# A change to a kernel

A Trainium2 kernel in Tile. Each change is traced through the code before it is run; then its result is given, and at the end why.

## The inputs

From the reference program:

~~~python
D_MODEL = 1024
BATCH = 1
SEQ = 256
DEPTH = 2
HEAD_DIM = 64
BRANCH_WIDTH = D_MODEL
N_BRANCH = 3
SSM_INNER = BRANCH_WIDTH
SSM_HEAD_DIM = 64
SSM_HEADS = SSM_INNER // SSM_HEAD_DIM
SSM_GROUPS = 4
SSM_HEADS_PER_GROUP = SSM_HEADS // SSM_GROUPS
SSM_STATE = 128
SSM_CONV_DIM = SSM_INNER + 2 * SSM_GROUPS * SSM_STATE
CONV_WIDTH = 4
SSD_CHUNK = 128
SWA_HEADS = BRANCH_WIDTH // HEAD_DIM
SWA_KV_HEADS = 4
SWA_GROUP = SWA_HEADS // SWA_KV_HEADS
SWA_WINDOW = 128
SWA_BLOCK = 128
FOX_HEADS = BRANCH_WIDTH // HEAD_DIM
FOX_BLOCK = 128
ROPE_THETA = 10000.0
NORM_EPS = 1e-6
IN_SIZES = (SSM_CONV_DIM, SSM_INNER, SSM_HEADS,
            SWA_HEADS * HEAD_DIM, SWA_KV_HEADS * HEAD_DIM, SWA_KV_HEADS * HEAD_DIM, BRANCH_WIDTH,
            FOX_HEADS * HEAD_DIM, FOX_HEADS * HEAD_DIM, FOX_HEADS * HEAD_DIM, FOX_HEADS, BRANCH_WIDTH,
            N_BRANCH * D_MODEL)
N_IN = sum(IN_SIZES)
DEPTH_2 = 1
MEM_LEN = 256
SSM_WIDTH = 512
SSM_GROUP = 16
SSM_STATE_2 = 64
def setup_inputs(seed=0):
    out = dict(first_inputs(seed))
    for name, value in second_inputs(seed + 1).items():
        if name != "x":
            out[name + "_2"] = value
    return out
def setup_inputs(seed=0):
    import zlib
    import numpy as np
    out = dict(_drawn_inputs(seed))
    spreads = {}
    factors = {'sinks': 3.731,
     'g_mem_2': 8.0,
     'lam_re_2': 64.0,
     'log_dt_2': 173.504,
     'c_im_2': 28.816,
     'g_q_2': 26.126,
     'g_k_2': 35.378,
     'g_qm_2': 6.594,
     'g_km_2': 7.961,
     'b_group_2': 52.976,
     'b_expert_2': 36.951,
     'lam_im_2': 8.0,
     'b_re_2': 8.0,
     'b_im_2': 8.0,
     'c_re_2': 8.0,
     'w_glu_2': 4.385,
     'g_ffn_2': 6.909}
    for name, (base, spread) in spreads.items():
        noise = np.random.default_rng([zlib.crc32(name.encode()), seed]).standard_normal(out[name].shape)
        drawn = base * np.exp(spread * noise) if base else spread * noise
        out[name] = __import__('jax').numpy.asarray(drawn.astype(out[name].dtype))
    for name, factor in factors.items():
        out[name] = (out[name] * factor).astype(out[name].dtype)
    return out
~~~

## The kernel

This version passes the check below. Parts that the changes do not touch are left out, as marked.

~~~python
import math
from contextlib import ExitStack, contextmanager
import numpy as np
import concourse.bass as bass
import concourse.tile as tile
from concourse import mybir
from concourse._compat import with_exitstack
import concourse._compat as _compat
def _warn_once_fixed(msg, *args, **kwargs):
    kwargs.pop("level", None)
_compat.warn_once_per_call_stack = _warn_once_fixed
_compat.log.warn_once_per_call_stack = _warn_once_fixed
# ... lines 13 to 20 left out
OP = mybir.AluOpType
AX = mybir.AxisListType
# ... lines 23 to 34 left out
OFF1 = {}
# ... lines 36 to 39 left out
    OFF1[_n] = _o
    _o += _s
def host_consts():
# ... lines 43 to 45 left out
    masks = np.zeros((3, 128, 128), np.float32)
# ... lines 47 to 98 left out
def tile_model(ctx: ExitStack, tc: tile.TileContext, I: dict, out: bass.AP):
    nc = tc.nc
    V, S, G, T = nc.vector, nc.scalar, nc.gpsimd, nc.tensor
    const = ctx.enter_context(tc.tile_pool(name="const", bufs=1))
    wp = ctx.enter_context(tc.tile_pool(name="wp", bufs=2))
    psum = ctx.enter_context(tc.tile_pool(name="psum", bufs=1, space=PS))
# ... lines 105 to 112 left out
    def wtile(shape, dt, name, bufs=2):
        return (scope[0] if name in common else scope[-1]).tile(shape, dt, name=name, bufs=bufs)
    @contextmanager
    def scoped(name):
        with tc.tile_pool(name=name, bufs=2) as p:
# ... lines 118 to 120 left out
    def mm(o, l, r, start, stop):
        T.matmul(o, l, r, start=start, stop=stop)
    x = const.tile([128, 2, 1024], F32, name="x")
    ident = const.tile([128, 128], F32, name="ident")
# ... lines 125 to 132 left out
    ident_r = const.tile([128, 128], F32R, name="ident_r")
# ... lines 134 to 139 left out
    def late_consts():
        S.copy(ident_r, ident)
        V.tensor_add(sel_r, ident[:, 0:64], ident[:, 64:128])
        S.mul(negsel_r, sel_r.bitcast(F32), -1.0)
        nc.sync.dma_start(rsign, I["c_rsign"])
        masks = wtile([128, 3, 128], F32, name="th")
        nc.sync.dma_start(masks, I["c_masks"].rearrange("m p n -> p m n"))
        S.copy(mask_r[:, 0, :], masks[:, 0, :])
        S.copy(mask_r[:, 1, :], masks[:, 1, :])
        S.copy(mask_r[:, 2, :], masks[:, 0, :])
        S.copy(mask_r[:, 3, :], masks[:, 2, :])
# ... lines 151 to 173 left out
    def wsplit(raw, n):
        scount[0] += 1
        hi, lo = (f() for f in halves[scount[0] % len(halves)])
        S.copy(hi[:, :, :n], raw[:, :, :n])
        (G if share[0] and scount[0] % share[0] == 0 else V).tensor_sub(
            lo[:, :, :n], raw[:, :, :n], hi[:, :, :n].bitcast(F32))
        return hi, lo
    def packed(ps, raw, xT):
        hi, lo = (w.rearrange("p a (b n) -> p (a b) n", b=4) for w in wsplit(raw, 512))
        for K in range(8):
            xh, xl = xT[K // 4]
            mm(ps, hi[:, K, :], xh[:, K % 4, :], K == 0, False)
            mm(ps, lo[:, K, :], xh[:, K % 4, :], False, False)
            mm(ps, hi[:, K, :], xl[:, K % 4, :], False, K == 7)
    def proj_tok(xT, src, c0, n, evict, KT=8):
        hv = wload(src, c0, n, KT)
        ps = [psum.tile([128, 512], F32, name="proj", bufs=3) for _ in range(2)]
        for i, (hi, lo) in enumerate(hv):
            for t in range(2):
                tt = slice(t * 128, t * 128 + 128)
                for j in range(2):
                    K = 2 * i + j
                    xh, xl = xT[K // 4]
                    k = K % 4
                    mm(ps[t][:, :n], xh[:, k, tt], hi[:, j, :n], K == 0, False)
                    mm(ps[t][:, :n], xh[:, k, tt], lo[:, j, :n], False, False)
                    mm(ps[t][:, :n], xl[:, k, tt], hi[:, j, :n], False, K == KT - 1)
        for t in range(2):
            evict(t, ps[t][:, :n])
    def proj_fm(xT, src, c0, n, evict, KT=8):
        for b0 in range(0, n // 128, 2):
            ps = [psum.tile([128, 512], F32, name="proj", bufs=3) for _ in range(2)]
            for k0 in range(0, KT, 4):
                hi, lo = (w.rearrange("p a (b n) -> p (a b) n", n=256)
                          for w in wpiece4(src, k0, c0 + b0 * 128))
                xh, xl = xT[k0 // 4]
                for b in range(2):
                    cs = slice(b * 128, b * 128 + 128)
                    for k in range(4):
                        mm(ps[b][:, :256], hi[:, k, cs], xh[:, k, :], k0 + k == 0, False)
                        mm(ps[b][:, :256], lo[:, k, cs], xh[:, k, :], False, False)
                        mm(ps[b][:, :256], hi[:, k, cs], xl[:, k, :], False, k0 + k == KT - 1)
            for b in range(2):
                evict(b0 + b, ps[b][:, :256])
# ... lines 218 to 221 left out
    def unit(claim=False, dt=F32):
        u = act.tile([128, 1024], dt, name="u", bufs=16)
        if claim:
            G.memset(u[:, 0:1].bitcast(F32), 0.0)
        return u
    def merged_tiles():
        return [unit(), unit()]
    def tsplit(src, t, half, scale=1.0):
        hi, lo = half
        tt = slice(t * 128, t * 128 + 128)
        ps = psum.tile([128, 4, 128], F32, name="tp", bufs=2)
        for b in range(4):
            T.transpose(ps[:, b, :], src[:, b * 128:(b + 1) * 128], ident)
        S.activation(hi[:, :, tt], ps, AF.Copy, scale=scale)
        V.scalar_tensor_tensor(lo[:, :, tt], ps, scale, hi[:, :, tt].bitcast(F32), op0=OP.mult, op1=OP.subtract)
    def rstd_of(ss, n, width, eps=EPS):
# ... lines 238 to 240 left out
        G.tensor_tensor(r2[:, :n], r[:, :n], neghalf[:, :n], op=OP.pow)
        return r2
    def norm_rows(xt, w_ap, dst):
        ss = wtile([128, 1], F32, name="ss")
        S.activation(dst, xt, AF.Square, accum_out=ss)
# ... lines 246 to 251 left out
    def normT(src, w_ap, wb=None):
        if wb is None:
            wb = load_row(w_ap, 1024)
        pair = [half_pair(), half_pair()]
        for t in range(2):
            h = unit()
# ... lines 258 to 263 left out
        S.activation(th, ps, AF.Tanh, scale=0.5)
        V.scalar_tensor_tensor(th, th, 1.0, ps, op0=OP.add, op1=OP.mult)
        V.tensor_mul(dst, dst, th)
    def run_steps(order, steps, usual):
        for step in order.split():
            step, _, k = step.partition("/")
            name, *arg = step.split(",")
# ... lines 271 to 308 stand in the diff
                               lsum[:, :nh, None].to_broadcast([128, nh, 512 // nh]), op0=OP.mult, op1=OP.mult)
    def layer(l):
        W = I["w_in"][l]
        if l == 0:
            with tc.high_priority(100000):
                xT = normT(x, None, row0)
            late_consts()
        else:
            xT = normT(x, I["norm_w"][l])
        Rs = RT = negA = cw = None
        def a_steps():
# ... lines 320 to 322 left out
            G.memset(wdf, 0.0)
# ... lines 324 to 328 left out
            for i, nme in enumerate(("dt", "cf")):
                nc.sync.dma_start(w16[:, i], W[:, OFF1[nme]:OFF1[nme] + 16].rearrange("(k p) n -> p k n", p=128))
            for c, nme, bias in rows:
                V.tensor_copy(wdv[:, :, c:c + 16], w16[:, nme == "cf"])
                nc.sync.dma_start(pb[c:c + 16, 0:1], I[bias][l].rearrange("(p o) -> p o", o=1))
# ... lines 334 to 336 left out
            S.activation(pb[:, 1:2], pb[:, 1:2], AF.Exp)
            V.tensor_mul(pb[:, 1:2], pb[:, 1:2], rsign[:, 1:2])
            dps = psum.tile([128, 512], F32, name="proj", bufs=3)
            packed(dps[:, :256], wdf, xT)
# ... lines 341 to 344 left out
            S.activation(a_, dps[:, :256], AF.Abs, bias=pb[:, 0:1])
            S.activation(a_, a_, AF.Exp, scale=-1.0)
# ... lines 347 to 357 left out
            V.tensor_tensor_scan(R, rsign[:, 2:3].to_broadcast([128, 256]), s_, 0.0, op0=OP.mult, op1=OP.add)
            Rs = wtile([128, 256], F32R, name="Rs", bufs=1)
            S.copy(Rs, R)
            V.tensor_sub(Rs[64:128], R[64:128], Rs[64:128].bitcast(F32))
            tp = psum.tile([128, 4, 128], F32, name="tp", bufs=2)
            for t in range(2):
                T.transpose(tp[:, t, :], R[:, t * 128:(t + 1) * 128], ident)
# ... lines 365 to 368 left out
        def a_conv():
# ... lines 370 to 372 left out
            V.memset(cr, 0.0)
            nc.sync.dma_start(cr[0:64], I["conv_w"][l].rearrange("j (b p) -> (j b) p", p=128))
            nc.sync.dma_start(cr[64:80], I["conv_b"][l].rearrange("(b p) -> b p", p=128))
            tp = psum.tile([128, 4, 128], F32, name="tp", bufs=2)
            T.transpose(tp[:, 0, :], cr, ident)
            V.tensor_scalar(cw, tp[:, 0, 0:80].rearrange("p (j b) -> p j b", j=5), 0.5, None, op0=OP.mult)
# ... lines 379 to 396 stand in the diff
        def c_v(c):
            vc[c] = halves2("")
            proj_tok(xT, W, OFF1["cv"] + 512 * c, 512, ev_copy(vc[c]))
        def c_att(g, t):
            if t == 0:
                yc[g] = halves2("claim")
            nS, nh = 128 * (t + 1), 4 // (t + 1)
            pv = psum.tile([128, 512], F32, name="pv", bufs=1)
            lsum = wtile([128, 8], F32, name="lsum")
# ... lines 406 to 417 stand in the diff
                j = 4 * c + b
                a = wtile([128, 256], F32, name="cva")
                S.activation(a, ps, AF.Identity, scale=cw[:, 3, j:j + 1], bias=cw[:, 4, j:j + 1])
                for d in range(1, 4):
                    V.scalar_tensor_tensor(a[:, d:], ps[:, :256 - d], cw[:, 3 - d, j:j + 1], a[:, d:],
                                           op0=OP.mult, op1=OP.add)
                th = wtile([128, 256], F32, name="cvt")
                S.activation(th, a, AF.Tanh)
                V.scalar_tensor_tensor(xs[c][:, b, :], th, 1.0, a, op0=OP.add, op1=OP.mult)
            return f
        def a_x(c):
            xs[c] = unit().rearrange("p (j s) -> p j s", j=4)
            proj_fm(xT, W, OFF1["xbc"] + 512 * c, 512, ev_xbc(c))
        def a_dt(c):
            if "ds" not in Q:
                Q["ds"] = wtile([128, 16], F32, name="dsk")
                nc.sync.dma_start(Q["ds"], bcast_rows(I["d_skip"][l], 16))
            xdt[c], ys[c] = halves2(""), halves2("")
            for t in range(2):
                tp = psum.tile([128, 4, 128], F32, name="tp", bufs=2)
                for j in range(4):
                    T.transpose(tp[:, j, :], xs[c][:, j, t * 128:t * 128 + 128], ident)
                tpv = tp.rearrange("p a (h d) -> p (a h) d", d=64)
                for dst, f in ((xdt, RT[:, t, 16 + 8 * c:24 + 8 * c]), (ys, Q["ds"][:, 8 * c:8 * c + 8])):
                    V.tensor_tensor(dst[c][:, t].rearrange("p (h d) -> p h d", h=8), tpv,
                                    f[:, :, None].to_broadcast([128, 8, 64]), op=OP.mult)
        def a_ssd(c, t):
            if t == 0:
                Q["cbt"] = []
                for g in (2 * c, 2 * c + 1):
                    ps = psum.tile([128, 512], F32, name="sc", bufs=2)
                    mm(ps[:, 0:256], xs[2][:, g, 0:128], xs[3][:, g, :], True, True)
                    mm(ps[:, 256:384], xs[2][:, g, 128:256], xs[3][:, g, 128:256], True, True)
                    cb = wtile([128, 384], F32, name="cbt")
                    S.copy(cb, ps[:, :384])
                    Q["cbt"].append(cb)
            pv = psum.tile([128, 512], F32, name="pv", bufs=1)
            nh = 4 // (t + 1)
            for h0 in range(8 * c, 8 * c + 8, nh):
                ps = psum.tile([128, 512], F32, name="sc", bufs=2)
                pw = ps.rearrange("p (h b l) -> p h b l", h=nh, b=t + 1)
                M = wtile([128, 512], F32, name="P", bufs=2)
                Mv = M.rearrange("p (h b l) -> p h b l", h=nh, b=t + 1)
                for i in range(nh):
                    h = h0 + i
                    rhs = Rs[:, None, t * 128:t * 128 + 128].to_broadcast([128, t + 1, 128])
                    mm(pw[:, i], sel_r[:, h:h + 1].to_broadcast([128, 128]), rhs, i == 0, False)
                mm(pw[:, :, t], ident_r, upper_r[:, None, :].to_broadcast([128, nh, 128]), False, True)
                for i in range(nh):
                    for b in range(t + 1):
                        S.activation(Mv[:, i, b], pw[:, i, b], AF.Exp, bias=negA[:, b, h0 + i:h0 + i + 1])
                cb = Q["cbt"][(h0 - 8 * c) // 4].rearrange("p (b l) -> p b l", b=3)
                E = G if knob[0] and (h0 // nh) % knob[0] == knob[0] - 1 else V
                if t == 0:
                    E.tensor_tensor(Mv[:, :, 0], Mv[:, :, 0], cb[:, 0:1].to_broadcast([128, nh, 128]), op=OP.mult)
                else:
                    E.tensor_tensor(Mv, Mv, cb[:, None, 1:3].to_broadcast([128, nh, 2, 128]), op=OP.mult)
                for i in range(nh):
                    hs = slice((h0 + i - 8 * c) * 64, (h0 + i - 8 * c) * 64 + 64)
                    for b in range(t + 1):
                        mm(pv[:, hs], Mv[:, i, b], xdt[c][:, b, hs], b == 0, b == t)
            V.tensor_add(ys[c][:, t], ys[c][:, t], pv)
        def post_a(c, t):
# ... lines 481 to 483 left out
            for g in range(2):
                S.activation(sq[:, g * 256:(g + 1) * 256], y[:, g * 256:(g + 1) * 256], AF.Square,
                             accum_out=ss[:, g:g + 1])
            r = rstd_of(ss, 2, 4 * 256)
            V.tensor_scalar(r[:, :2], r[:, :2], 0.5, None, op0=OP.mult)
            for g in range(2):
                gs = slice(g * 256, g * 256 + 256)
                V.scalar_tensor_tensor(y[:, gs], y[:, gs], r[:, g:g + 1],
                                       Q["nw"][:, c * 512 + g * 256:c * 512 + g * 256 + 256], op0=OP.mult, op1=OP.mult)
        def b_q(c):
            if not qb:
                qb.update({t: unit() for t in range(2)})
            proj_tok(xT, W, OFF1["bq"] + 512 * c, 512,
                     lambda t, ps: S.mul(qb[t][:, 512 * c:512 * c + 512], ps, 0.125))
        def b_kv():
            Q["kv"] = halves2("")
            proj_tok(xT, W, OFF1["bk"], 512, ev_copy(Q["kv"], S.copy))
        def rope(dst, src, t, nh):
            c = rope_t[:, t, 0, None, :].to_broadcast([128, nh, 32])
            s = rope_t[:, t, 1, None, :].to_broadcast([128, nh, 32])
# ... lines 504 to 506 left out
            E = G if knob[0] else V
            E.tensor_mul(dst[:, :, 0:32], x1, c)
            E.tensor_mul(uv, x2, s)
            E.tensor_sub(dst[:, :, 0:32], dst[:, :, 0:32], uv)
            E.tensor_mul(dst[:, :, 32:64], x2, c)
            E.tensor_mul(uv, x1, s)
# ... lines 513 to 521 stand in the diff
            tt = slice(t * 128, t * 128 + 128)
            qr = unit()
            rope(qr.rearrange("p (h d) -> p h d", h=16), qb[t].rearrange("p (h d) -> p h d", h=16), t, 16)
            kr = wtile([128, 4, 2, 64], F32, name="kr", bufs=1)
            rope(kr[:, :, 0, :], Q["kv"][:, t, 0:256].rearrange("p (h d) -> p h d", h=4), t, 4)
            V.tensor_copy(kr[:, :, 1, :], kr[:, :, 0, :])
            for c in range(2):
                tp = psum.tile([128, 4, 128], F32, name="tp", bufs=2)
                for j in range(4):
                    T.transpose(tp[:, j, :], qr[:, (4 * c + j) * 128:(4 * c + j + 1) * 128], ident)
                S.copy(Q["qT"][c][:, :, tt], tp)
# ... lines 533 to 540 stand in the diff
            sk, kT, qT = Q["sk"], Q["kT"], Q["qT"]
            nS, nh = 128 * (t + 1), 4 // (t + 1)
            pv = psum.tile([128, 512], F32, name="pv", bufs=1)
            lsum = wtile([128, 8], F32, name="lsum")
            def masks(o):
# ... lines 546 to 558 stand in the diff
            if i not in zp:
                zp[i] = [half_pair(), half_pair()]
                if i == 0:
                    Q["nw"] = load_row(I["ssm_norm_w"][l], 1024)
            y = ybr[i][c]
            proj_tok(xT, W, OFF1["abc"[i] + "z"] + 512 * c, 512, lambda t, ps: mul_silu2(y[:, t], ps))
# ... lines 565 to 568 left out
        def gate(i, c):
# ... lines 570 to 574 left out
            proj_tok(xT, W, OFF1["gates"] + 1024 * i + 512 * c, 512, ev_g)
        def pr(i, c):
            if "m" not in Q:
                Q["m"] = merged_tiles()
            cs, gt, first = slice(512 * c, 512 * c + 512), gts[i, c], ("m", c) not in Q
            E = G if knob[0] else V
            Q["m", c] = True
            def ev_p(t, ps):
                m = Q["m"][t][:, cs]
                if first:
# ... lines 585 to 589 left out
        steps = dict(dt=a_steps, cw=a_conv, ck=c_k, cq=c_q, cv=c_v, ca=c_att, ax=a_x, ad=a_dt, as_=a_ssd, bq=b_q, bk=b_kv, br=b_rope, ba=b_att,
                     z=z, g=gate, p=pr)
        run_steps(ORDER1[l], steps, SH1)
        merged = Q["m"]
# ... lines 594 to 598 left out
    def layer_out(l, pair):
        for c in range(2):
            cs = slice(512 * c, 512 * c + 512)
            proj_tok(pair, I["w_out"][l], 512 * c, 512,
                     lambda t, ps: V.tensor_add(x[:, t, cs], x[:, t, cs], ps))
    def sin_args():
        arg = unit()[:, 0:592]
# ... lines 606 to 611 left out
        V.tensor_tensor(ang.rearrange("p (t d) -> p t d", t=2), inv[:, None, :].to_broadcast([128, 2, 32]),
                        pf[:, :, None].to_broadcast([128, 2, 32]), op=OP.mult)
# ... lines 614 to 627 left out
        V.tensor_copy(rows[64:80, :].rearrange("p (a n) -> p a n", a=2), ld[64:80, :, None].to_broadcast([16, 2, 64]))
        tp = psum.tile([128, 4, 128], F32, name="tp", bufs=2)
        T.transpose(tp[:, 0, :], rows, ident)
# ... lines 631 to 646 left out
        for k, step in enumerate((1, 16)):
            G.iota(tsm[:, k], pattern=[[step, 16]], base=0, channel_multiplier=0,
                   allow_small_or_imprecise_dtypes=True)
        w = unit()
# ... lines 651 to 653 left out
        tb = tsm[:, :, None, :].to_broadcast(full)
        def times(dst, src):
            V.tensor_tensor(dst.rearrange("p (k j t) -> p k j t", k=2, j=16), tb,
                            src[:, None, :, None].to_broadcast(full), op=OP.mult)
# ... lines 658 to 665 left out
        V.tensor_scalar(av, av, TWO_PI, None, op0=OP.mult)
# ... lines 667 to 670 left out
        S.activation(cs[:, 256:848], arg, AF.Sin, scale=-1.0, bias=half_pi)
# ... lines 672 to 682 left out
        V.tensor_scalar(t3, t1, 127.0, 8388608.0, op0=OP.add, op1=OP.mult)
# ... lines 684 to 686 left out
        V.scalar_tensor_tensor(dst, t2, 1.0, t3.bitcast(F32), op0=OP.add, op1=OP.mult)
# ... lines 688 to 710 left out
    class S5:
# ... lines 712 to 748 left out
                tp = psum.tile([128, 4, 128], F32, name="tp", bufs=2)
# ... lines 750 to 755 left out
            tp = psum.tile([128, 4, 128], F32, name="tp", bufs=2)
# ... lines 757 to 781 left out
            bu = psum.tile([128, 512], F32, name="sc", bufs=2)
# ... lines 783 to 801 left out
            ps = psum.tile([128, 512], F32, name="pv", bufs=1)
# ... lines 803 to 817 left out
        def glu(self):
# ... lines 819 to 826 left out
            proj_fm([self.hp], I["w_glu_2"][0], 0, 512, ev, KT=4)
            return op_
    def rms_heads(src, nh, hd, grow, dst):
# ... lines 830 to 834 left out
        if hd == 128:
            for h in range(nh):
                S.activation(sq[:, h * hd:(h + 1) * hd], sv[:, h], AF.Square, accum_out=ss[:, h:h + 1])
# ... lines 838 to 840 left out
        else:
            S.activation(sq[:, :n], src, AF.Square)
            V.tensor_reduce(ss[:, :nh], sq[:, :n].rearrange("p (h d) -> p h d", h=nh), axis=AX.X, op=OP.add)
            rs = rstd_of(ss[:, :nh], nh, hd)
            V.tensor_tensor(dv, sv, rs[:, :nh, None].to_broadcast([128, nh, hd]), op=OP.mult)
        V.tensor_tensor(dv, dv, grow[:, None, :].to_broadcast([128, nh, hd]), op=OP.mult)
    def rope2(dst, src, cs, t, nh):
        c, s = (cs[:, k + 512 + 32 * t:k + 544 + 32 * t][:, None, :].to_broadcast([128, nh, 32]) for k in (256, 848))
# ... lines 849 to 857 left out
    def unit_row(ap):
        w = unit()
        nc.sync.dma_start(w, bcast_rows(ap, 1024))
        return w
    def mem_norm():
        mt = [unit(), unit()]
# ... lines 864 to 867 left out
        for t in range(2):
            h = unit()
# ... lines 870 to 873 left out
    def mem_kv(pair):
        kmT = unit().rearrange("p (j s) -> p j s", j=4)
        vm = unit().rearrange("p (t d) -> p t d", t=2)
        gk = load_row(I["g_km_2"][0], 128, name="gkm", bufs=1)
        def ev(t, ps):
            k = wtile([128, 512], F32, name="P")
            rms_heads(ps, 4, 128, gk, k)
            tp = psum.tile([128, 4, 128], F32, name="tp", bufs=2)
            for j in range(4):
                T.transpose(tp[:, j, :], k[:, j * 128:j * 128 + 128], ident)
            S.copy(kmT[:, :, t * 128:t * 128 + 128], tp)
        proj_tok(pair, I["w_mem_kv_2"][0], 0, 512, ev)
        proj_tok(pair, I["w_mem_kv_2"][0], 512, 512, lambda t, ps: S.copy(vm[:, t], ps))
        return kmT, vm
    def final_norm(wb):
        for t in range(2):
            h = unit()
            ss = wtile([128, 1], F32, name="ss")
            S.activation(h, x[:, t], AF.Square, accum_out=ss)
            r = rstd_of(ss, 1, 1024)
            V.scalar_tensor_tensor(x[:, t], x[:, t], r[:, 0:1], wb, op0=OP.mult, op1=OP.mult)
    def block2(pair=None):
        W = I["w_in_2"][0]
        mpair = xT = kmT = vm = u_fm = s5 = wm = wf = par = None
        def memory_norm():
            nonlocal mpair, wf
            mpair = mem_norm()
            if pair is not None:
# ... lines 902 to 911 left out
        def finish_layer():
            if pair is not None:
                layer_out(1, pair)
                final_norm(wf)
        def normed():
            nonlocal xT
            xT = normT(x, None, wm)
        def memory_kv():
            nonlocal kmT, vm
            kmT, vm = mem_kv(mpair)
        def inputs():
            nonlocal u_fm
            u_fm = unit().rearrange("p (q s) -> p q s", q=4)
            proj_fm(xT, W, OFF2["u"], 512, lambda b, ps: S.copy(u_fm[:, b, :], ps))
            s5.start(u_fm)
        gq = load_row(I["g_q_2"][0], 64, name="gq", bufs=1)
        V.tensor_scalar(gq, gq, 0.125, None, op0=OP.mult)
# ... lines 929 to 932 left out
        selm = {}
        qr, qT, iT, kT, vk = [], None, None, None, ()
        vd = wtile([128, 2, 64], F32, name="vd", bufs=1)
        wi = wtile([128, 2, 4], F32, name="wi", bufs=1)
        def ev_kv(t, ps):
# ... lines 938 to 942 left out
            S.copy(vd[:, t], ps[:, 64:128])
# ... lines 944 to 947 left out
            S.copy(kin, ps[:, 384:448])
# ... lines 949 to 951 left out
            S.mul(wi[:, t], ps[:, 448:452], 0.5)
        def ev_q(t, ps):
            qn = wtile([128, 512], F32, name="P")
            rms_heads(ps, 8, 64, gq, qn)
            rope2(qr[t][:, 0:512].rearrange("p (h d) -> p h d", h=8), qn.rearrange("p (h d) -> p h d", h=8), par[0], t, 8)
        def keys():
            nonlocal iT, kT
# ... lines 959 to 965 stand in the diff
                tp = psum.tile([128, 4, 128], F32, name="tp", bufs=2)
# ... lines 967 to 975 stand in the diff
            proj_tok(xT, W, OFF2["q"], 512, ev_q)
            for t in range(2):
                tp = psum.tile([128, 4, 128], F32, name="tp", bufs=2)
                for j in range(4):
                    T.transpose(tp[:, j, :], qr[t][:, j * 128:j * 128 + 128], ident)
                S.copy(qT[:, :, t * 128:t * 128 + 128], tp)
        def positions():
            nonlocal vk
            sb = unit(True)
# ... lines 985 to 988 left out
            kh, kl, valid, isc = (sb[:, 256 * k:256 * k + 256] for k in range(4))
# ... lines 990 to 997 left out
            V.tensor_scalar(tq[:, 1], pq, 4095, None, op0=OP.bitwise_and)
            V.tensor_copy(qf, tq)
            vk = kh, kl, valid, isc, qf
        def select(t):
            kh, kl, valid, isc, qf = vk
# ... lines 1003 to 1022 stand in the diff
            V.tensor_add(isc, isc, neg)
            m8 = wtile([128, 8], F32, name="m8")
            for r in range(8):
                V.max(m8, isc)
                V.match_replace(isc, m8, isc, -3e38)
            V.scalar_tensor_tensor(isc, isc, -3e38, valid, op0=OP.is_equal, op1=OP.mult)
            sm = wtile([128, 256], F32R, name="selm")
            V.tensor_scalar(sm, isc, -NEG, NEG, op0=OP.mult, op1=OP.add)
            selm[t] = sm
        def dsa(t):
            if t == 0:
                R["dsa"] = half_pair()
            yd = unit()[:, 0:512]
# ... lines 1036 to 1046 stand in the diff
            R["qmT"] = qmT = unit().rearrange("p (j s) -> p j s", j=4)
            def ev_qm(t, ps):
                k = wtile([128, 512], F32, name="P")
                rms_heads(ps, 4, 128, gqm, k)
                tp = psum.tile([128, 4, 128], F32, name="tp", bufs=2)
                for j in range(4):
                    T.transpose(tp[:, j, :], k[:, j * 128:j * 128 + 128], ident)
                S.copy(qmT[:, :, t * 128:t * 128 + 128], tp)
            proj_tok(xT, W, OFF2["qm"], 512, ev_qm)
        def memory(t):
            if t == 0:
                R["mem"] = half_pair()
            qmT = R["qmT"]
            ym = unit()[:, 0:512]
            pv = psum.tile([128, 512], F32, name="pv", bufs=1)
            lsum = wtile([128, 8], F32, name="lsum")
# ... lines 1063 to 1070 stand in the diff
            R["gate", i, c] = gt = unit().rearrange("p (t d) -> p t d", t=2)
            proj_tok(xT, W, OFF2["gates"] + 1024 * i + 512 * c, 512,
                     lambda t, ps: S.activation(gt[:, t], ps, AF.Tanh, scale=0.5))
        def up(i, c):
            name, w = (("ssm", "w_up_ssm_2"), ("dsa", "w_up_dsa_2"), ("mem", "w_up_mem_2"))[i]
            gt = R["gate", i, c]
# ... lines 1077 to 1079 left out
            cs_ = slice(512 * c, 512 * c + 512)
            def ev_p(t, ps):
                if i == 2:
                    V.scalar_tensor_tensor(merged[t][:, cs_], gt[:, t], 1.0, ps, op0=OP.add, op1=OP.mult)
                else:
                    V.scalar_tensor_tensor(gt[:, t], gt[:, t], 1.0, ps, op0=OP.add, op1=OP.mult)
                    (G if i == 1 else V).tensor_add(merged[t][:, cs_], merged[t][:, cs_], gt[:, t])
# ... lines 1087 to 1089 left out
        def ahead(n):
            for _ in range(n):
# ... lines 1092 to 1103 left out
        for c in range(2):
            cs_ = slice(512 * c, 512 * c + 512)
# ... lines 1106 to 1109 left out
    kinds = dict(w=lambda: flat(wp.tile([128, 2, 512], F32, name="wraw", bufs=RAW)),
                 h=lambda: flat(wp.tile([128, 2, 512], F32, name="whi", bufs=WHI)),
                 l=lambda: flat(wp.tile([128, 2, 512], F32, name="wlo", bufs=WLO)),
                 T=lambda: flat(act.tile([128, 4, 256], F32, name="Thi", bufs=4)),
# ... lines 1114 to 1116 left out
                 b=lambda: const.tile([128, 1024], F32, name="rowb", bufs=1), u=unit)
    def ring():
        n = turns[0]
        turns[0] += 1
        if n < len(RING):
            w = kinds[RING[n]]()
            slots.append(w)
# ... lines 1124 to 1130 left out
    def fetch():
# ... lines 1132 to 1143 left out
        last.append(d)
        fetched.append(((nme, e, i), w))
# ... lines 1146 to 1151 left out
    def first_max(v, n, wts, oh, mx):
        r = v.shape[1]
        V.tensor_reduce(mx, v, axis=AX.X, op=OP.max)
        V.tensor_tensor(oh, v, mx[:, :, None].to_broadcast([128, r, n]), op=OP.is_equal)
        V.tensor_tensor(oh, oh, wts[:, None, :n].to_broadcast([128, r, n]), op=OP.mult)
        cm = wtile([128, 8], F32, name="fm_c")[:, :r]
        V.tensor_reduce(cm, oh, axis=AX.X, op=OP.max)
        V.tensor_tensor(oh, oh, cm[:, :, None].to_broadcast([128, r, n]), op=OP.is_equal)
    def runit(claim=False):
        return unit(claim, F32R)
    def router_weights():
        wr = unit()[:, 0:288].rearrange("p (k n) -> p k n", k=8)
# ... lines 1164 to 1167 left out
        V.tensor_tensor(wr, wr, g[:, :, None].to_broadcast([128, 8, 36]), op=OP.mult)
        wrs = runit()[:, 0:576].rearrange("p (k n) -> p k n", k=8)
        S.copy(wrs[:, :, 0:36], wr)
# ... lines 1171 to 1177 left out
    def moe(router):
# ... lines 1179 to 1181 left out
        S.copy(upper, upper_f)
        ones = wtile([128, 128], F32R, name="ones", bufs=1)
        V.tensor_scalar(ones, upper_f, 0.0, 1.0, op0=OP.mult, op1=OP.add)
        id2 = wtile([128, 36], F32, name="id2", bufs=1)
        V.tensor_add(id2, ident[:, 0:36], ident[:, 36:72])
# ... lines 1187 to 1191 left out
        for e in range(8):
            G.memset(wts[:, e:e + 1], float(8 - e))
# ... lines 1194 to 1199 left out
        b_ = lambda v, n: v[:, :, None].to_broadcast([128, 2, n])
        with tc.high_priority(HPR):
            for c in range(2):
                for t in range(2):
                    cs = slice(512 * c, 512 * c + 512)
# ... lines 1205 to 1220 left out
            tp = psum.tile([128, 4, 128], F32, name="tp", bufs=2)
# ... lines 1222 to 1286 left out
            tp = psum.tile([128, 4, 128], F32, name="tp", bufs=2).rearrange("p (k a) s -> p k (a s)", k=2)
# ... lines 1288 to 1296 left out
                tp = psum.tile([128, 4, 128], F32, name="tp", bufs=2)
# ... lines 1298 to 1331 left out
            tp = psum.tile([128, 4, 128], F32, name="tp", bufs=2)
# ... lines 1333 to 1339 left out
            po = [psum.tile([128, 512], F32, name="sc", bufs=2) for _ in range(2)]
# ... lines 1341 to 1353 left out
                ps = psum.tile([128, 512], F32, name="pv", bufs=1) if t == 0 else \
                    psum.tile([128, 4, 128], F32, name="tp", bufs=2).rearrange("p a s -> p (a s)")
# ... lines 1356 to 1365 left out
        firsts.extend(unit(True) for _ in range(FIRST))
# ... lines 1367 to 1398 left out
        V.tensor_reduce(om, tm, axis=AX.X, op=OP.max)
        V.tensor_scalar(om, om, float(CAP), None, op0=OP.is_gt)
# ... lines 1401 to 1416 left out
                tp = psum.tile([128, 4, 128], F32, name="tp", bufs=2)
# ... lines 1418 to 1443 left out
                    tp = psum.tile([128, 4, 128], F32, name="tp", bufs=2)
# ... lines 1445 to 1448 left out
                    po = [psum.tile([128, 512], F32, name="sc", bufs=2) for _ in range(2)]
# ... lines 1450 to 1458 left out
    def run_moe(router):
        phase.close()
        scope[:] = [ctx.enter_context(tc.tile_pool(name="moe", bufs=2))]
        extra.append(ctx.enter_context(tc.tile_pool(name="wx", bufs=1)))
# ... lines 1463 to 1493 left out
~~~

## The check

Each version is built for the chip and then run in the instruction-level simulator with its race detector on. The run must end, and the outputs must be finite and agree with the reference within bounds. A version can fail by a data race, a semaphore race, a deadlock, NaN or inf, wrong values, a read of memory that it has not written, or a refusal by the build. The simulator fills memory that was never written with NaN and refuses most reads of bytes that still belong to an earlier tile. Tile gives a tile its slot at its first write; tiles of one tag take their slots in the order in which the code first writes them, while other ready work may be reordered; a deadlock over slots is found when the kernel is built.

## Change 1, to the kernel above

~~~diff
--- before.py
+++ after.py
@@ -271,38 +271,45 @@
             knob[0] = int(k or 0)
             share[0] = int(k) if k and name not in OWN else usual
             steps[name](*(int(v) for v in arg))
-    def attn_heads(heads, scores, vsrc, pv, pcol, nS, l_out, sink=None, masks=None):
+    def attn_heads(groups, scores, vsrc, pv, pcol, nS, lsum, sink=None, masks=None):
         nb = nS // 128
-        nh = len(heads)
-        sc = psum.tile([128, 512], F32, name="sc", bufs=2)
-        scv = sc[:, :nh * nS].rearrange("p (h s) -> p h s", h=nh)
-        for i, h in enumerate(heads):
-            scores(h, scv[:, i, :], i == 0)
-        if masks is not None:
-            masks(scv)
-        nm = wtile([128, 8], F32, name="nm", bufs=4)
-        V.tensor_reduce(nm[:, :nh], scv, axis=AX.X, op=OP.max, negate=True)
-        if sink is not None:
-            ns, sk = sink
-            V.tensor_tensor(nm[:, :nh], nm[:, :nh], ns, op=OP.min)
-            V.tensor_tensor(nm[:, 4:4 + nh], nm[:, :nh], sk, op=OP.add)
-        P = wtile([128, 512], F32, name="P", bufs=2)
-        for i, h in enumerate(heads):
-            S.activation(P[:, i * nS:(i + 1) * nS], scv[:, i, :], AF.Exp, bias=nm[:, i:i + 1],
-                         accum_out=l_out[:, i:i + 1])
-        if sink is not None:
-            es = wtile([128, 4], F32, name="es", bufs=4)
-            S.activation(es[:, :nh], nm[:, 4:4 + nh], AF.Exp)
-            V.tensor_tensor(l_out, l_out, es[:, :nh], op=OP.add)
-        tp = psum.tile([128, 4, 128], F32, name="tp", bufs=2)
-        n = nh * nb
-        for j in range(n):
-            T.transpose(tp[:, j, :], P[:, j * 128:(j + 1) * 128], ident)
-        PT = wtile([128, 4, 128], F32, name="PT", bufs=2)
-        S.copy(PT[:, :n, :], tp[:, :n, :])
-        for i, h in enumerate(heads):
-            for b in range(nb):
-                mm(pv[:, pcol(h)], PT[:, i * nb + b, :], vsrc(h, b), b == 0, b == nb - 1)
+        hs = [list(range(g.start, g.stop, g.step or 1)) for g in groups]
+        nh = len(hs[0])
+        sc = [psum.tile([128, 512], F32, name="sc", bufs=2) for _ in groups]
+        scv = [v[:, :nh * nS].rearrange("p (h s) -> p h s", h=nh) for v in sc]
+        for i in range(nh):
+            for v, h in zip(scv, hs):
+                scores(h[i], v[:, i, :], i == 0)
+        for v, g, heads in zip(scv, groups, hs):
+            if masks is not None:
+                masks(v)
+            nm = wtile([128, 8], F32, name="nm", bufs=4)
+            V.tensor_reduce(nm[:, :nh], v, axis=AX.X, op=OP.max, negate=True)
+            if sink is not None:
+                ns, sk = (k[:, g] for k in sink)
+                V.tensor_tensor(nm[:, :nh], nm[:, :nh], ns, op=OP.min)
+                V.tensor_tensor(nm[:, 4:4 + nh], nm[:, :nh], sk, op=OP.add)
+            P = wtile([128, 512], F32, name="P", bufs=2)
+            for i, h in enumerate(heads):
+                S.activation(P[:, i * nS:(i + 1) * nS], v[:, i, :], AF.Exp, bias=nm[:, i:i + 1],
+                             accum_out=lsum[:, h:h + 1])
+            if sink is not None:
+                es = wtile([128, 4], F32, name="es", bufs=4)
+                S.activation(es[:, :nh], nm[:, 4:4 + nh], AF.Exp)
+                V.tensor_tensor(lsum[:, g], lsum[:, g], es[:, :nh], op=OP.add)
+            tp = psum.tile([128, 4, 128], F32, name="tp", bufs=2)
+            n = nh * nb
+            for j in range(n):
+                T.transpose(tp[:, j, :], P[:, j * 128:(j + 1) * 128], ident)
+            PT = wtile([128, 4, 128], F32, name="PT", bufs=2)
+            S.copy(PT[:, :n, :], tp[:, :n, :])
+            for i, h in enumerate(heads):
+                for b in range(nb):
+                    mm(pv[:, pcol(h)], PT[:, i * nb + b, :], vsrc(h, b), b == 0, b == nb - 1)
+    def by_halves(nh):
+        return [[slice(h0 + j, h0 + 2 * nh, 2) for j in range(2)] for h0 in range(0, 8, 2 * nh)]
+    def half_of(h):
+        return slice(64 * (h % 2), 64 * (h % 2) + 64)
     def head_norm(dst, pv, lsum, f=0.5, nh=8):
         V.reciprocal(lsum[:, :nh], lsum[:, :nh])
         V.scalar_tensor_tensor(dst.rearrange("p (h d) -> p h d", h=nh), pv.rearrange("p (h d) -> p h d", h=nh), f,
@@ -379,18 +386,11 @@
         kz, qc, vc, yc, xs, xdt, ys, qb, yb, zp, gts, Q = ({} for _ in range(12))
         def halves2(n):
             return unit(n == "claim").rearrange("p (t d) -> p t d", t=2)
-        def ev_k(c):
-            def f(b, ps):
-                S.copy(kz[c][0][0:64, b, :], ps[0:64, :])
-                V.tensor_copy(kz[c][1][64:128, b, :], ps[64:128, :])
-            return f
         def ev_copy(dst, eng=V.tensor_copy):
             return lambda t, ps: eng(dst[:, t, :], ps)
         def c_k(c):
-            kz[c] = [unit().rearrange("p (h s) -> p h s", h=4) for _ in range(2)]
-            for j in range(2):
-                G.memset(kz[c][j][64 * (1 - j):64 * (1 - j) + 64], 0.0)
-            proj_fm(xT, W, OFF1["ck"] + 512 * c, 512, ev_k(c))
+            k = kz[c] = unit().rearrange("p (h s) -> p h s", h=4)
+            proj_fm(xT, W, OFF1["ck"] + 512 * c, 512, lambda b, ps: S.copy(k[:, b, :], ps))
         def c_q(c):
             q = qc[c] = unit().rearrange("p (j s) -> p j s", j=4)
             proj_fm(xT, W, OFF1["cq"] + 512 * c, 512, lambda b, ps: S.mul(q[:, b, :], ps, 0.125))
@@ -406,12 +406,13 @@
             def masks(o):
                 mm(o[:, :, nS - 128:], ident_r, causal_r[:, None, :].to_broadcast([128, nh, 128]), False, True)
             def scores(h, o, first):
-                mm(o, qc[g][:, h // 2, t * 128:t * 128 + 128], kz[g][h % 2][:, h // 2, :nS], first, False)
+                p = half_of(h)
+                mm(o, qc[g][p, h // 2, t * 128:t * 128 + 128], kz[g][p, h // 2, :nS], first, False)
                 mm(o, negsel_r[:, 32 + 8 * g + h:33 + 8 * g + h].to_broadcast([128, 128]), Rs[:, :nS], False, False)
-            for h0 in range(0, 8, nh):
-                attn_heads(list(range(h0, h0 + nh)), scores,
+            for groups in by_halves(nh):
+                attn_heads(groups, scores,
                            lambda h, b: vc[g][:, b, h * 64:h * 64 + 64], pv,
-                           lambda h: slice(h * 64, h * 64 + 64), nS, lsum[:, h0:h0 + nh], masks=masks)
+                           lambda h: slice(h * 64, h * 64 + 64), nS, lsum, masks=masks)
             head_norm(yc[g][:, t], pv, lsum)
         def ev_xbc(c):
             def f(b, ps):
@@ -513,9 +514,8 @@
             E.tensor_add(dst[:, :, 32:64], dst[:, :, 32:64], uv)
         def b_rope(t):
             if t == 0:
-                Q["qT"], Q["kT"] = ([unit().rearrange("p (j s) -> p j s", j=4) for _ in range(2)] for _ in range(2))
-                for j in range(2):
-                    G.memset(Q["kT"][j][64 * (1 - j):64 * (1 - j) + 64], 0.0)
+                Q["qT"] = [unit().rearrange("p (j s) -> p j s", j=4) for _ in range(2)]
+                Q["kT"] = unit().rearrange("p (j s) -> p j s", j=4)
                 sk = Q["sk"] = wtile([128, 2, 16], F32, name="sk", bufs=1)
                 nc.sync.dma_start(sk[:, 0], bcast_rows(I["sinks"][l], 16))
                 V.tensor_scalar(sk[:, 1], sk[:, 0], -1.0, None, op0=OP.mult)
@@ -533,8 +533,7 @@
             tp = psum.tile([128, 4, 128], F32, name="tp", bufs=2)
             for j in range(4):
                 T.transpose(tp[:, j, :], kr[:, j].rearrange("p a d -> p (a d)"), ident)
-            S.copy(Q["kT"][0][0:64, :, tt], tp[0:64])
-            V.tensor_copy(Q["kT"][1][64:128, :, tt], tp[64:128])
+            S.copy(Q["kT"][:, :, tt], tp)
         def b_att(g, t):
             if t == 0:
                 yb[g] = halves2("claim")
@@ -546,13 +545,13 @@
                 m = causal_r if t == 0 else swa2_r.rearrange("p a b -> p (a b)")
                 mm(o, ident_r, m[:, None, :].to_broadcast([128, nh, nS]), False, True)
             def scores(h, o, first):
-                mm(o, qT[g][:, h // 2, t * 128:t * 128 + 128], kT[h % 2][:, 2 * g + h // 4, :nS], first, False)
-            for h0 in range(0, 8, nh):
-                H = slice(8 * g + h0, 8 * g + h0 + nh)
-                attn_heads(list(range(h0, h0 + nh)), scores,
+                p = half_of(h)
+                mm(o, qT[g][p, h // 2, t * 128:t * 128 + 128], kT[p, 2 * g + h // 4, :nS], first, False)
+            for groups in by_halves(nh):
+                attn_heads(groups, scores,
                            lambda h, b: Q["kv"][:, b, 256 + 64 * (2 * g + h // 4):320 + 64 * (2 * g + h // 4)],
-                           pv, lambda h: slice(h * 64, h * 64 + 64), nS, lsum[:, h0:h0 + nh],
-                           sink=(sk[:, 1, H], sk[:, 0, H]), masks=masks)
+                           pv, lambda h: slice(h * 64, h * 64 + 64), nS, lsum,
+                           sink=(sk[:, 1, 8 * g:8 * g + 8], sk[:, 0, 8 * g:8 * g + 8]), masks=masks)
             head_norm(yb[g][:, t], pv, lsum)
         ybr = (ys, yb, yc)
         def z(i, c):
@@ -959,7 +958,6 @@
             qr.extend(unit() for _ in range(2))
             iT = unit().rearrange("p (j s) -> p j s", j=4)
             kT = unit().rearrange("p (j s) -> p j s", j=4)
-            G.memset(kT, 0.0)
             proj_tok(xT, W, OFF2["k"], 452, ev_kv)
             for t in range(2):
                 tt = slice(t * 128, t * 128 + 128)
@@ -967,9 +965,7 @@
                 for j in range(4):
                     T.transpose(tp[:, j, :], qr[t][:, 512 + j * 128:640 + j * 128], ident)
                 S.copy(iT[:, 0:2, tt], tp[:, 0:2, :])
-                for j in range(2):
-                    V.tensor_copy(kT[0:64, 2 * j, tt], tp[0:64, 2 + j, :])
-                    V.tensor_copy(kT[64:128, 2 * j + 1, tt], tp[64:128, 2 + j, :])
+                V.tensor_copy(kT[:, 0:2, tt], tp[:, 2:4, :])
         def queries():
             nonlocal qT
             qT = unit().rearrange("p (j s) -> p j s", j=4)
@@ -1003,20 +999,21 @@
             V.tensor_scalar(valid, kh, qf[:, 0, t:t + 1], 8192.0, op0=OP.subtract, op1=OP.mult)
             V.tensor_add(valid, valid, kl)
             V.tensor_scalar(valid, valid, qf[:, 1, t:t + 1], None, op0=OP.is_le)
+            ps = [psum.tile([128, 512], F32, name="sc", bufs=2) for _ in range(2)]
             for p in range(2):
-                ps = psum.tile([128, 512], F32, name="sc", bufs=2)
                 for a in range(2):
-                    h = 2 * p + a
-                    mm(ps[:, 256 * a:256 * a + 256], iT[:, p, t * 128:t * 128 + 128], kT[:, 2 + a, :], True, True)
-                rl = wtile([128, 512], F32, name="P")
-                S.activation(rl, ps, AF.Relu)
-                for a in range(2):
-                    h = 2 * p + a
-                    if h == 0:
-                        V.tensor_scalar(isc, rl[:, 0:256], wi[:, t, 0:1], None, op0=OP.mult)
-                    else:
-                        V.scalar_tensor_tensor(isc, rl[:, 256 * a:256 * a + 256], wi[:, t, h:h + 1], isc,
-                                               op0=OP.mult, op1=OP.add)
+                    mm(ps[a][:, 256 * p:256 * p + 256], iT[half_of(a), p, t * 128:t * 128 + 128],
+                       kT[half_of(a), 1, :], True, True)
+            rl = []
+            for a in range(2):
+                rl.append(wtile([128, 512], F32, name="P"))
+                S.activation(rl[a], ps[a], AF.Relu)
+            for h in range(4):
+                r = rl[h % 2][:, 256 * (h // 2):256 * (h // 2) + 256]
+                if h == 0:
+                    V.tensor_scalar(isc, r, wi[:, t, 0:1], None, op0=OP.mult)
+                else:
+                    V.scalar_tensor_tensor(isc, r, wi[:, t, h:h + 1], isc, op0=OP.mult, op1=OP.add)
             neg = wtile([128, 256], F32, name="cvt")
             V.tensor_scalar(neg, valid, -NEG, NEG, op0=OP.mult, op1=OP.add)
             V.tensor_mul(isc, isc, valid)
@@ -1036,11 +1033,12 @@
             pv = psum.tile([128, 512], F32, name="pv", bufs=1)
             lsum = wtile([128, 8], F32, name="lsum")
             def scores(h, o, first):
-                mm(o, qT[:, h // 2, t * 128:t * 128 + 128], kT[:, h % 2, :], True, False)
-                mm(o, ident_r, selm[t], False, True)
-            for h0 in range(0, 8, 2):
-                attn_heads([h0, h0 + 1], scores, lambda h, b: vd[:, b, :], pv,
-                           lambda h: slice(h * 64, h * 64 + 64), 256, lsum[:, h0:h0 + 2])
+                mm(o, qT[half_of(h), h // 2, t * 128:t * 128 + 128], kT[half_of(h), 0, :], first, False)
+            def masks(o):
+                mm(o, ident_r, selm[t][:, None, :].to_broadcast([128, 2, 256]), False, True)
+            for groups in by_halves(2):
+                attn_heads(groups, scores, lambda h, b: vd[:, b, :], pv,
+                           lambda h: slice(h * 64, h * 64 + 64), 256, lsum, masks=masks)
             head_norm(yd, pv, lsum, 1.0)
             tsplit(yd, t, R["dsa"])
         def mem_q():
@@ -1063,8 +1061,8 @@
             def scores(h, o, first):
                 mm(o, qmT[:, h, t * 128:t * 128 + 128], kmT[:, h, :], True, True)
             for h0 in (0, 2):
-                attn_heads([h0, h0 + 1], scores, lambda h, b: vm[:, b, h * 128:h * 128 + 128], pv,
-                           lambda h: slice(h * 128, h * 128 + 128), 256, lsum[:, h0:h0 + 2])
+                attn_heads([slice(h0, h0 + 2)], scores, lambda h, b: vm[:, b, h * 128:h * 128 + 128], pv,
+                           lambda h: slice(h * 128, h * 128 + 128), 256, lsum)
             head_norm(ym, pv, lsum, 1.0, nh=4)
             tsplit(ym, t, R["mem"])
         def gate(i, c):
~~~

### Trace

1. Hunks in order.
- `attn_heads`: takes `groups` of slices; one "sc" PSUM tile (bufs=2) per group; score matmuls alternate between the tiles; `lsum` indexed by head; tags "nm", "P", "es", "tp", "PT", "pv".
- `by_halves`, `half_of`: new index helpers.
- `c_k`: `kz[c]` is one "u" tile; `ev_k` and two `G.memset` go.
- `c_att`: 64-partition q·k matmul, then the 128-partition `negsel_r` matmul into the same `o`.
- `b_rope`: `Q["kT"]` is one tile, memsets go, one `S.copy` from `tp`.
- `b_att`: half slices; `sink` passes 8 columns.
- `keys`: memset of `kT` goes; one copy `kT[:, 0:2, tt]`.
- `select`: two "sc" tiles, two "P" tiles, half slices.
- `dsa`: start flag `first`; mask as one broadcast matmul.
- `memory`: a single group per call.

2. Head indices. `by_halves(4)`: h0=0, groups {0,2,4,6}, {1,3,5,7}. `by_halves(2)`: h0=0 gives {0,2}, {1,3}; h0=4 gives {4,6}, {5,7}. Each of heads 0..7 occurs once, and `nh*nS` is 4×128 or 2×256 = 512 columns, one bank. `accum_out=lsum[:, h:h + 1]` fills columns 0..7 before `head_norm`. In `memory`, `slice(0,2)` and `slice(2,4)` with `g.step or 1` fill columns 0..3, matching `nh=4`.

3. Slots. Do two live "sc" tiles starve the tag? At t=1, call one first writes sc[0], then sc[1], taking both slots. Call two's sc[0] waits for the readers of the earlier sc[0]: reduce and Exp of {0,2}, which depend on nothing from call two. "P", "tp" and "PT" take one tile per group, each consumed by instructions written before the next group's. In `select`, both Relu outputs take the two "P" slots; the h loop reads them, and none of its instructions needs a third. "u" demand falls by one per `c_k` and by one in `b_rope`. No cycle forms on the printed lines.

4. Accumulation flags in `attn_heads`. For `dsa`, h0=0: i=0 writes sc[0] columns 0:256 (head 0, start) and sc[1] 0:256 (head 1, start); i=1 writes columns 256:512 of each without start. The Trainium skill, "PSUM — Partial Sum Buffer", states that the first flagged matmul clears the written-bits of its whole bank on the quadrants it writes, and that an unflagged matmul overwrites where bits are clear. The outputs span 128 partitions and two live tiles sit in separate banks, so head 1's start leaves sc[0] alone. The mask matmul then adds over all 512 columns, every bit set. In `select` every matmul is `True, True`: p=1 clears bits, p=0's data in columns 0:256 stays for the Relu. The `pv` groups still run `b == 0` to `b == nb - 1` head by head. Values are sound here.

5. Layouts and first writers. `kz[c]`: `S.copy(k[:, b, :], ps)` for b=0..3 writes all 128 partitions × 256; block b holds head 2b on 0:64 and head 2b+1 on 64:128, as the old `ev_k` halves show. `half_of(h)` with `h // 2` picks the same rows of q and k; contraction over 64 equals the old zero-padded one. `Q["kT"][:, :, tt]`: `kr[:, :, 1, :]` duplicates `kr[:, :, 0, :]`, so both halves hold the key; `:nS` at t=1 needs both tt, as before. `keys`: `kT[:, 0]` = `tp[:, 2]`, `kT[:, 1]` = `tp[:, 3]`. Old `dsa` read `kT[:, h % 2]`, halves of `tp[:, 2]`; new reads `kT[half_of(h), 0]`, the same. Old `select` read `kT[:, 2 + a]`, halves of `tp[:, 3]`; new `kT[half_of(a), 1]`. Blocks 2:4 are unwritten and no printed line reads them. Head 2p+a lands in `ps[a]` column block p, and `rl[h % 2]` block `h // 2` retrieves it. All reads have writers.

6. Removed memsets. The first write of each key tile moves from GpSimd to the `S.copy` or `V.tensor_copy`; the readers depend on those copies as data. The slot is taken later.

7. Operands. In each 64-row matmul both operands take the same `p`, starting at 0 or 64, and the output starts at partition 0, the match that the Trainium skill, "TensorE: Matmul & The Clock Gate", requires of the tile position. `sk[:, 1, 8g:8g+8][:, g]` and `lsum[:, g]` are step-2 fp32 free-dim patterns starting at partition 0; for {1,3,5,7} `slice(1, 8, 2)` gives 4 columns, equal to `nh`. The `dsa` mask moves 2×256 = 512 columns. All legal.

8. Row tiles across banks. Even heads use rows 0:64, odd heads rows 64:128. The PSUM page warns that TensorE writes from different row tiles must not reach one bank at once. In `b_att`, `dsa` and `select` the score matmuls into sc[0] / `ps[0]` are all rows 0:64 and into sc[1] / `ps[1]` all rows 64:128, so the pair that can overlap writes separate banks.

9. Half-row and full-row writes into one bank. In `c_att`, `scores` issues `mm(o, qc[g][p, ...], kz[g][p, ...], first, False)` and directly `mm(o, negsel_r[...], Rs[:, :nS], False, False)` into the same `o`. PE order at t=0: q·k head 0 (rows 0:64, sc[0]), negsel (0:128, sc[0]), q·k head 1 (64:128, sc[1]), negsel (0:128, sc[1]), q·k head 2 (0:64, sc[0]), on to head 7, then `masks`. Can two neighbours in one bank be in flight together as different row tiles? The measured collision is between row tiles of one tiling mode, and the TensorE page ties overlap to differing row groups while matmuls start and end in program order. A 128-row matmul holds all four row groups, so it shares rows with either 64-row neighbour; within sc[0] the half-row writes all use 0:64, within sc[1] all 64:128. No bank sees two disjoint row ranges while one tile lives. How a detector classes a 64-row write followed by a 128-row write, the Trainium skill does not say.

10. Slot reuse. A bank that held rows 0:64 may next receive rows 64:128. The new tile's first write waits for the old tile's release, which follows the VectorE reduce and ScalarE Exp that waited on its matmuls; the two row tiles are separated by those waits. `masks(v)` is likewise a full-row matmul, as in step 9.

11. Weighing. Indices, flags, first writers and slots all close on printed lines. The riskiest new access is the half-row q·k matmul followed by the full-row `negsel_r` or mask matmul in one bank; a bank conflict there is the main residual risk, ahead of a build refusal on the strided slices. The disjoint row tiles are kept apart by `sc = [psum.tile(...) for _ in groups]` together with `slice(h0 + j, h0 + 2 * nh, 2)`. The forecast is a pass.

Verdict before the run: it passes the check (chance of passing: 77 in 100).

### Result

The version passed the check. It also gave the right result on a Trainium2 chip.

## Why change 1 passed

A near version failed with a data race:

~~~text
PsumBankConflict: PSUM bank conflict (core 0): PE WRITE(sc_9855) and the earlier PE WRITE(sc_9855) both use PSUM bank 7, partitions 0-31, and nothing orders them: the earlier instruction is PE instruction #5426 and engine PE is only synchronized with PE instructions through #5419. PSUM collision: two Tensor Engine matmuls from different row tiles (stationary operands at SBUF partitions 0 and 64, tiling mode 64x128) write the same PSUM bank quadrant (partitions 0-127 and 0-127) without ordering. The PE array runs different row tiles of one tiling mode concurrently; on trn2 this is NRT error 1004 (PSUM_COLLISION) at 4 or more fp32 columns per matmul and silently wrong sums at 1-2 columns.
[cut]
~~~

From that version to this one:

~~~diff
--- before.py
+++ after.py
@@ -1000,18 +1000,19 @@
             V.tensor_add(valid, valid, kl)
             V.tensor_scalar(valid, valid, qf[:, 1, t:t + 1], None, op0=OP.is_le)
+            ps = [psum.tile([128, 512], F32, name="sc", bufs=2) for _ in range(2)]
             for p in range(2):
-                ps = psum.tile([128, 512], F32, name="sc", bufs=2)
                 for a in range(2):
-                    mm(ps[:, 256 * a:256 * a + 256], iT[half_of(a), p, t * 128:t * 128 + 128], kT[half_of(a), 1, :],
-                       True, True)
-                rl = wtile([128, 512], F32, name="P")
-                S.activation(rl, ps, AF.Relu)
-                for a in range(2):
-                    h = 2 * p + a
-                    if h == 0:
-                        V.tensor_scalar(isc, rl[:, 0:256], wi[:, t, 0:1], None, op0=OP.mult)
-                    else:
-                        V.scalar_tensor_tensor(isc, rl[:, 256 * a:256 * a + 256], wi[:, t, h:h + 1], isc,
-                                               op0=OP.mult, op1=OP.add)
+                    mm(ps[a][:, 256 * p:256 * p + 256], iT[half_of(a), p, t * 128:t * 128 + 128],
+                       kT[half_of(a), 1, :], True, True)
+            rl = []
+            for a in range(2):
+                rl.append(wtile([128, 512], F32, name="P"))
+                S.activation(rl[a], ps[a], AF.Relu)
+            for h in range(4):
+                r = rl[h % 2][:, 256 * (h // 2):256 * (h // 2) + 256]
+                if h == 0:
+                    V.tensor_scalar(isc, r, wi[:, t, 0:1], None, op0=OP.mult)
+                else:
+                    V.scalar_tensor_tensor(isc, r, wi[:, t, h:h + 1], isc, op0=OP.mult, op1=OP.add)
             neg = wtile([128, 256], F32, name="cvt")
             V.tensor_scalar(neg, valid, -NEG, NEG, op0=OP.mult, op1=OP.add)
~~~

The change replaces zero-padded 128-row contractions with 64-row ones: `half_of` puts even heads on SBUF partitions 0:64 and odd heads on 64:128. These are two row tiles of one tiling mode. The Trainium skill, "PSUM — Partial Sum Buffer", states that such writes must not reach one bank quadrant together, and the message states the same rule.

The near version's `select` took one `ps` per p and wrote `ps[:, 256 * a:256 * a + 256]` for a=0 (rows 0:64), then a=1 (rows 64:128): disjoint columns, one bank, queue order only. The message names two writes of one "sc" tile, `sc_9855`, bank 7, stationary operands at partitions 0 and 64. That is this pair: no other printed code of the near version puts both row halves in one "sc" tile, and nothing else differs between the versions. The kernel before the change also put both heads in one tile, but contracted over all 128 rows against the zero-padded `kT`, so there was one row tile.

The passing version allocates `ps = [psum.tile(...) for _ in range(2)]` and writes `ps[a][:, 256 * p:256 * p + 256]`. `ps[0]` receives only rows 0:64 and `ps[1]` only rows 64:128, in separate live tiles. `attn_heads` does the same with one "sc" tile per group of `by_halves`. At 256 columns the message gives error 1004 on trn2; no chip run of the near version is shown.

The trace in hindsight. The forecast was right. Step 8 decided it: in `select`, `dsa` and `b_att` the score matmuls into each "sc" tile use one row half only, which is what the near version's `select` lacked. Step 9 left open how the detector treats a 64-row write followed by a 128-row write into one bank; the simulator raised no conflict for it, and the separate chip run gave the right result. The strided slices doubted in step 11 were accepted by the build. Step 5 rested partly on left-out lines of `ev_kv`, inferring the key layout from the old reads; step 3 judged "u" slots without the left-out step order.

To carry over. When a change narrows matmul operands to partition halves such as 0:64 and 64:128, list for each PSUM tile which row ranges write it, in helper code like `select` as well as the main attention loop.
